# A change to a kernel

A Trainium2 kernel in Tile. Each change is traced through the code before it is run; then its result is given, and at the end why.

## The inputs

From the reference program:

~~~python
D_MODEL = 2048
BATCH = 1
SEQ = 256
DEPTH = 1
DEC_BATCH = 8
DEC_SEQ = 8
PAST_LEN = 2048
PAGE_SIZE = 128
DH_A = 128
H_A = (D_MODEL // 2) // DH_A
W_A = H_A * DH_A
H_IDX = 16
D_IDX = 64
TOPK_MAX = 256
Q_BLOCK = 32
DK_B = 128
DV_B = 128
H_B = (D_MODEL // 4) // DV_B
W_B = H_B * DV_B
HGRN_CHUNK = 64
DH_M = 128
H_M = (D_MODEL // 4) // DH_M
W_M = H_M * DH_M
N_MEM = 256
ROPE_THETA = 500000.0
ROPE_FRAC = 4
LN_EPS = 1e-5
RMS_EPS = 1e-6
ALPHA = (2.0 * DEPTH) ** 0.25
BETA = (8.0 * DEPTH) ** -0.25
IN_SPLITS = (W_A, W_A, W_A, W_A, H_IDX * D_IDX, D_IDX, H_IDX,
             H_B * DK_B, H_B * DK_B, W_B, W_B, W_M, W_M)
N_IN = sum(IN_SPLITS)
kernel_name = "hymba_dsa_hgrn2_memxattn_step"
~~~

The reference program's inputs, by name, type and shape:

~~~text
x_prompt: float32 [1, 256, 2048]
x_sample: float32 [8, 8, 2048]
mem_prompt: float32 [1, 256, 2048]
cache_k: float32 [1, 160, 128, 8, 128]
cache_v: float32 [1, 160, 128, 8, 128]
cache_idx_k: float32 [1, 160, 128, 64]
state_hgrn: float32 [1, 8, 4, 128, 128]
cache_mem_k: float32 [1, 8, 256, 4, 128]
cache_mem_v: float32 [1, 8, 256, 4, 128]
page_table: int32 [8, 16]
w_in: float32 [1, 2048, 8272]
lb_logits: float32 [2, 512]
hgrn_norm_g: float32 [1, 128]
w_mem_k: float32 [1, 2048, 512]
w_mem_v: float32 [1, 2048, 512]
w_out: float32 [1, 2048, 2048]
ln_g: float32 [1, 2048]
ln_b: float32 [1, 2048]
~~~

## The kernel

This version passes the check below. Parts that the changes do not touch are left out, as marked.

~~~python
import math
from contextlib import ExitStack
import numpy as np
import concourse.bass as bass
import concourse.tile as tile
from concourse import mybir
from concourse._compat import with_exitstack
F32 = mybir.dt.float32
F32R = mybir.dt.float32r
BF = mybir.dt.bfloat16
I32 = mybir.dt.int32
U8 = mybir.dt.uint8
AF = mybir.ActivationFunctionType
OP = mybir.AluOpType
AX = mybir.AxisListType
ALPHA = 2.0 ** 0.25
LN_EPS = 1e-5
RMS_EPS = 1e-6
NEG = -1e30
FLOOR = -3e38
TINY = 1e-30
QS = 128 ** -0.5
NS, NT = 64, 320
PAST = 2048
HALF = 1032
PROJECTIONS = ["ikw", "iq", "aq", "ak", "av", "b0", "b1", "g0", "b2", "g1", "b3", "mem", "mq", "g3", "g2"]
PAGES = ["K0", "K1", "K2", "V0", "V1", "K3", "V2", "V3", "XK0", "XK1", "XV0", "XV1"]
DEFER = (0,)
MIX = [(1, 2), (1, 4), (1, 6), (2, 0)]
KORDER = (0, 2, 4, 6, 12, 14, 8, 10)
RES = 7
PACE = 4.8
HOMES = 5
EARLY = [(2, 1), (2, 3), (2, 5), (2, 6), (2, 7)]
PATIENCE = 9.0
SOON = 0.4
LAG = 1.5
LAG2 = 0.8
VISIT_WAIT = 9.0
HASTE = 2.0
CALM = 4.0
IDLE = 3.0
LOOK = 3
TABLES = {AF.Exp: "exp_ln", AF.Ln: "exp_ln", AF.Silu: "silu", AF.Sqrt: "sqrt"}
EXP_LN = 6
PORT = ("tensor_tensor", "tensor_add", "tensor_sub", "tensor_mul", "scalar_tensor_tensor", "tensor_scalar", "tensor_copy",
        "tensor_tensor_scan")
GROUPS = [(b, hp, 64 * b + 32 * hp) for b in range(2) for hp in range(2)]
LEVELS = [64, 32, 16, 8, 4, 2, 1]
LOW = {2: 192, 3: 224, 4: 256, 5: 304, 6: 352, 7: 400}
class Plan:
    LAT = {"PE": 0.25, "ACT": 0.3, "DVE": 0.2, "POOL": 0.15, "DMA": 0.2}
    def __init__(self):
        self.t = dict.fromkeys(("PE", "ACT", "DVE", "POOL", "SP", "DMA", "HW"), 0.0)
        self.w, self.r, self.by, self.slots, self.now = {}, {}, {}, {}, 0.0
        self.split, self.skip, self.pinned = set(), set(), set()
        self.before, self.port = {k: set() for k in self.t}, []
    def key(self, ap):
        n = ap.tensor.name
        return (n, ap.offset) if n in self.split else n
    def slot(self, tag, bufs, name):
        live = self.slots.setdefault(tag, [])
        if len(live) >= bufs:
            old = live[0] if tag in ("wh", "wl") else min((x for x in live if x not in self.pinned), key=self.last)
            live.remove(old)
            self.w[name] = self.last(old)
        live.append(name)
    def last(self, k):
        return max(self.w.get(k, 0.0), self.r.get(k, 0.0))
    def until(self, k):
        return math.inf if k in self.pinned else self.last(k)
    def slot_free(self, tag, bufs):
        live = self.slots.get(tag, [])
        return 0.0 if len(live) < bufs else sorted(self.until(k) for k in live)[len(live) - bufs]
    def n_free(self, tag, bufs):
        return bufs - sum(self.until(k) > self.now for k in self.slots.get(tag, []))
    def avail(self, ap):
        return self.w.get(self.key(ap), 0.0)
    def run(self, eng, cost, outs, ins, port=False):
        ko = [self.key(a) for a in outs]
        ki = [self.key(a) for a in ins]
        t = max([self.t[eng], self.now]
                + [self.w.get(k, 0.0) for k in ki if k not in self.skip and self.by.get(k) != eng]
                + [self.last(k) for k in ko if self.by.get(k) != eng])
        if eng != "PE" and t == self.t[eng] and not self.before[eng].isdisjoint(ki):
            t += 0.11
        if eng == "DVE" and port:
            for a, b in self.port:
                if a <= t < b - 0.1:
                    t = b - 0.1
        if eng == "POOL" and port:
            self.port = self.port[-5:] + [(t, t + cost)]
        self.before[eng] = set(ko)
        self.t[eng] = end = t + cost
        for k in ki:
            self.r[k] = max(self.r.get(k, 0.0), end)
        for k in ko:
            self.w[k] = end + self.LAT[eng]
            self.by[k] = eng
    def dma(self, q, out, in_):
# ... lines 101 to 106 left out
        else:
            t = max(t, self.avail(in_))
        self.t[q] = t
        if q != "POOL":
# ... lines 111 to 122 left out
class Engine:
    def __init__(self, plan, name, raw):
        self.plan, self.name, self.raw, self.tables, self.shape = plan, name, raw, None, (128, 128)
    def __getattr__(self, op):
        f = getattr(self.raw, op)
        plan, eng = self.plan, self.name
        def call(*a, **k):
# ... lines 130 to 150 left out
    def load_set(self, name):
        if name and name != self.tables:
            self.tables = name
            if name == "exp_ln":
                nc = self.raw.bass
                self.raw.add_instruction(mybir.InstLoadActFuncSet(
                    act_func_set_id=EXP_LN, name=nc.get_next_instruction_name(), engine=mybir.EngineType.Activation))
            self.plan.t["ACT"] = max(self.plan.t["ACT"], self.plan.now) + 1.3
    def cost(self, op, outs, ins, n):
        if self.name == "PE":
# ... lines 161 to 174 left out
            return turn + 2 * max(0.109, n / 1200 + 0.002) * (0.5 if shape[0] == 64 else 1)
        scalars = sum(math.prod(x.shape[1:]) == 1 for x in ins) if n > 1 else 0
        sb = all(x.space != bass.MemoryType.PSUM for x in outs + ins)
        if self.name == "ACT":
            return ((112 if sb else 62) + n) / 1200 + 0.09 * scalars + (0.1 if len(outs) > 1 else 0)
# ... lines 180 to 190 left out
        return (66 + n * f) / 960 + 0.055 * scalars
def need(*aps, ps=1, lag=0.0, visit=0.0):
    return (aps, ps, lag, visit)
@with_exitstack
def hymba_step(ctx: ExitStack, tc: tile.TileContext, I, O):
    nc = tc.nc
    plan = Plan()
    PE, ACT, DVE, POOL, SP = (Engine(plan, n, e) for n, e in (
        ("PE", nc.tensor), ("ACT", nc.scalar), ("DVE", nc.vector), ("POOL", nc.gpsimd), ("SP", nc.sync)))
    pool = ctx.enter_context(tc.tile_pool(name="sb", bufs=1))
    psum = ctx.enter_context(tc.tile_pool(name="ps", bufs=1, space=bass.MemoryType.PSUM))
    ctx.enter_context(tc.manual_schedule())
    uid = [0]
    BUFS = {"t": 17, "s8": 10, "pg": 5, "bp": 2, "wr": 3, "wh": 4, "wl": 4, "S": 3, "row": 4, "mA": 2, "mB": 2, "pj": 2}
    def new(shape, tag, dt=F32, p=None):
        uid[0] += 1
        bufs = BUFS.get(tag, 1)
        t = (p or pool).tile(shape, dt, name=f"{tag}_{uid[0]}", tag=tag, bufs=bufs)
        plan.slot(tag, bufs, t.tensor.name)
        if tag in ("t", "bp"):
            live[t.tensor.name] = [tag, 1]
        return t
    live = {}
    def keep(t):
        if t.tensor.name in live:
            live[t.tensor.name][1] += 1
    def free(*ts):
        for t in ts:
            e = live.get(t.tensor.name)
            if e:
                e[1] -= 1
                if e[1] == 0:
                    del live[t.tensor.name]
    def has_room(k, tag="t", spare=0):
        return sum(e[0] == tag for e in live.values()) + k + spare <= BUFS[tag]
    def room(k, tag="t", spare=0):
        while not has_room(k, tag, spare() if callable(spare) else spare):
            yield
    def const(shape, name, dt=F32):
        return pool.tile(shape, dt, name=name, tag=name, bufs=1)
    def T(cols=NT, dt=F32):
        return new([128, cols], "t", dt)
    def T8():
        return new([128, 8], "s8")
    held = {"mA": 0, "mB": 0, "w": 0}
    def hold(shape, which):
        if which in held:
            held[which] += 1
        return new(shape, which, F32, psum)
    def n_free(which):
        return min(plan.n_free(which, 2), 2 - held[which])
    def PS(shape, which=None, dt=F32):
        if which is None:
            fa, fb = [(held[w] == 2, plan.slot_free(w, 2)) for w in ("mA", "mB")]
            which = "mA" if fa <= fb else "mB"
        return new(shape, which, dt, psum)
    def TT(op, out, a, b):
        n = math.prod(out.shape[1:])
        d = max(plan.t["DVE"], plan.now) + (66 + n) / 960 + hold_dve[0]
        p = max(plan.t["POOL"], plan.now) + (170 + 2.0 * n) / 960
        (DVE if d <= p else POOL).tensor_tensor(out, a, b, op=op)
    outq = []
    hold_dve = [0.0]
    def spare():
        return 0 if AQ else 0
    def store(dst, src):
        keep(src)
        outq.append((dst, src))
# ... lines 259 to 272 left out
    one = const([128, 1], "one")
# ... lines 274 to 276 left out
    maskb = const([128, HALF], "maskb", BF)
    early, stacked = new([128, 2880], "cat0"), new([128, 2240], "cat1", F32R)
    plan.split |= {early.tensor.name, stacked.tensor.name}
    plan.skip |= {xh.tensor.name, xl.tensor.name, avS.tensor.name}
    acc_, w1_, m64_, wnat = (early[:, a:b] for a, b in ((2048, 2432), (2432, 2688), (2688, 2752), (2752, 2784)))
    ecb = T(256)
    e16, cb = ecb[:, 0:128], ecb[:, 128:256]
# ... lines 284 to 290 left out
    done = set()
    IQ, AQ, AK, AV, BX, MQ, GT = {}, {}, {}, {}, {}, {}, {}
    st = {}
    sh_idx = [i ^ 8 if i < 16 else i for i in range(32)]
    sh_main = [i ^ 16 for i in range(32)]
    def rope(ps, idx):
        c, s = tabi if idx else (tabm[:, 0, :], tabm[:, 1, :])
        sh, x = T(), T()
        DVE.stream_shuffle(sh, ps, sh_idx if idx else sh_main)
        DVE.tensor_mul(x, ps, c)
        TT(OP.mult, sh, sh, s)
        return x, sh
# ... lines 303 to 319 left out
    def ev_ikw(ps):
        sh, x, ik, wsb = T(), T(), T(), T()
        DVE.stream_shuffle(sh[0:64], ps[0:64], sh_idx)
        DVE.tensor_mul(x[0:64], ps[0:64], tabi[0][0:64])
        ACT.copy(wsb[64:80], ps[64:80])
        DVE.tensor_mul(sh[0:64], sh[0:64], tabi[1][0:64])
        DVE.tensor_add(ik[0:64], x[0:64], sh[0:64])
        DVE.tensor_add(ik[64:128], x[0:64], sh[0:64])
        st["ik"], st["wsb"] = ik, wsb
        store(O["ikT"], ik[0:64])
        free(sh, x)
        done.add("ikw")
    def ev_aq(h):
        def f(ps):
            x, sh = rope(ps, False)
            AQ[h] = T(256)
            r = h // 4 * 16 + h % 2 * 8
            TT(OP.add, st["qpad"][:, :, h, r:r + 8], x[:, 256:320].rearrange("p (b t) -> p b t", b=8),
               sh[:, 256:320].rearrange("p (b t) -> p b t", b=8))
            TT(OP.add, AQ[h], x[:, 0:256], sh[:, 0:256])
            free(x, sh)
            done.add(("aq", h))
        return f
    def ev_ak(h):
        def f(ps):
            x, sh = rope(ps, False)
            TT(OP.add, x, x, sh)
            AK[h] = x
            free(sh)
            ACT.copy(akS[:, h, :], x[:, 256:320])
            store(O["kT"][h], x)
            done.add(("ak", h))
        return f
    def ev_av(h):
        def f(ps):
            AV[h] = T()
            ACT.copy(AV[h], ps)
            store(O["vT"][h], AV[h])
            done.add(("av", h))
        return f
    def ev_b(key):
        def f(ps):
            BX[key] = T()
            ACT.copy(BX[key], ps)
            done.add(key)
        return f
    def ev_mq(h):
        def f(ps):
            MQ[h] = st["mq", h] = T()
            ACT.copy(MQ[h], ps)
            keep(MQ[h])
            done.add(("mq", h))
        return f
    def pad_queries():
        yield from wait(("mq", 0))
        yield from room(1, "bp")
        st["mqpad"] = x = new([128, 8, 4, 32], "bp")
        POOL.memset(x, 0.0)
        for h in range(4):
            yield from wait(("mq", h))
            q = st.pop(("mq", h))
            yield need(q, ps=0)
            ACT.copy(x[:, :, h, 8 * h:8 * h + 8], q[:, 256:320].rearrange("p (b t) -> p b t", b=8))
            free(q)
        done.add("mqpad")
    cat_seen = {}
    cat_left = {("s", c): 5 if c < 8 else 2 if c < 12 else 4 for c in range(16)}
    cat_left.update({("p", c): 2 for c in range(16)})
    def cat_tile(c):
        if "cat" not in st:
            st["cat"] = [new([128, n, NT], f"cat{i}") for i, n in enumerate((9, 7))]
            plan.split.update(t.tensor.name for t in st["cat"])
        return st["cat"][c // 9][:, c % 9, :]
    def cat_put(c, part, cols, src, eng=None):
        out = cat_tile(c)[:, cols]
        if src.ndim > 2:
            out = out.rearrange("p (b q) -> p b q", b=src.shape[1])
        cat_left["p" if part == "p" else "s", c] -= 1
        if (c, part) in cat_seen:
            DVE.tensor_mul(out, out, src)
        else:
            cat_seen[c, part] = 1
            (eng or DVE.tensor_copy)(out, src)
    late = []
    def ev_gate(c, flush):
        def f(ps):
            GT[c] = T()
            ACT.copy(GT[c], ps)
            if flush:
                for g in sorted(GT):
                    ACT.activation(GT[g], GT[g], AF.Silu)
                gates = dict(GT)
                GT.clear()
                bg.insert(0, [gate(c, gates), None])
# ... lines 414 to 416 left out
    def gate(c, gates):
        for g, t in sorted(gates.items()):
            yield need(t, ps=0)
            cat_put(g, "p", slice(0, 256), t[:, 0:256])
            if g < 12:
                cat_put(g, "s", slice(256, 320), t[:, 256:320])
            else:
                for q in range(2):
                    s = slice(256 + 32 * q, 288 + 32 * q)
                    cat_put(g, ("s", q), s, t[:, s])
            free(t)
        done.add(("gate", c))
    wspec = []
    def add_T(src, evac, cols=128, nk=8):
        for k0 in range(0, 16, nk):
            wspec.append(dict(kind="T", k0=k0, nk=nk, n=nk * cols, cols=cols, nq=nk // 2, evac=evac,
                              src=src[:, k0:k0 + nk, :].rearrange("p a c -> p (a c)")))
    wt = I["wt"]
    def add_block(kind, i):
        nk = 2 if (kind, i) in (("ikw", 0), ("iq", 0)) else 8
        if kind == "ikw":
            add_T(I["wik"], ev_ikw, 80, nk)
        elif kind == "mem":
            for k in range(16):
                wspec.append(dict(kind="mem", k=k, n=1024, nq=2, src=I["wm"][:, k, :]))
        else:
            base, ev = {"iq": (32, ev_iq), "aq": (0, ev_aq), "ak": (8, ev_ak), "av": (16, ev_av), "mq": (56, ev_mq),
                        "bf": (44, None), "bq": (40, None), "bi": (48, None), "g": (24, None)}[kind]
            if kind == "g":
# ... lines 446 to 458 left out
    def add_wo(n, k, ms, acc, ref=None):
        wspec.append(dict(kind="wo", nch=n, k=k, n=1024, nq=2, ms=ms, acc=acc, ref=ref, res=False, fin=(), stop=(),
                          src=I["wo"][n, :, k:k + 2, :].rearrange("p a c -> p (a c)")))
    rest = [(n, k) for n in DEFER for k in range(0, 8, 2)]
    def add_rest():
        n, k = rest.pop(0)
        add_wo(n, k, (2,), "rest")
        wspec[-1]["fin"] = (2,) if k == 6 else ()
    last = (8, 10, 12, 14, 0, 2, 4, 6)
    early_k = list(last[-HOMES:])
    def add_kept(k):
        add_wo(3, k, (0,), "main")
        wspec[-1]["res"] = True
# ... lines 472 to 500 left out
    WR, WH, WL = {}, {}, {}
    def load_w(i):
        s = wspec[i]
        WR[i] = s["home"] if "home" in s else new([128, 1024], "wr")
        SP.dma_start(WR[i][:, 0:s["n"]], s["src"])
        if s["kind"] == "mem":
            s["raw"] = T(256)
            SP.dma_start(s["raw"], I["memT"][:, s["k"], :])
# ... lines 509 to 517 left out
        raw = WR[i][:, w * j:w * j + w]
# ... lines 519 to 549 left out
    PG = {}
    def page(e):
        return SP.value_load(ptab[0:1, e:e + 1])
    in_s = set()
    def page_tag(n):
        if n > nunit + LOOK:
            return None
        if (len(PG) - len(in_s) + ("q" in st) + ("more" in st) + ci_live(0) < BUFS["pg"]
                and plan.slot_free("pg", BUFS["pg"]) <= plan.now + 0.2):
            return "pg"
        ahead = sum(kind == "K" and u == 0 for kind, _, u in punits[nunit:n + 1])
        if (len(S) + len(in_s) + ci_live(1) + ahead + sum(("r", m) in st for m in range(2)) < BUFS["S"]
                and plan.slot_free("S", BUFS["S"]) <= plan.now + 0.2):
            return "S"
        return None
    numbers = {}
    def number(n, b, j):
        p, u = punits[n][1:]
        return page((2 * p + b) * 16 + 2 * u + j)
    def numbers_ahead():
        for m in range(npg, npg + 2):
            n, b = divmod(m, 2)
            if n < len(punits) and punits[n][0] in "KV":
                for j in range(2):
                    if (n, b, j) not in numbers:
                        numbers[n, b, j] = number(n, b, j)
                        return
# ... lines 577 to 590 left out
    def pair(x, hp):
        return x.rearrange("p (a b c) -> p b a c", a=2, b=2)[:, hp]
    S, PTt, VACC, RS = {}, {}, {}, {}
    def key_scores(p, u, ps):
        c = 512 * (u // 2)
        plan.pinned.discard(ps.tensor.name)
        ACT.activation(S[p][:, c:c + 512], ps, AF.Copy, scale=QS)
        if u == 7:
            done.add(("K", p))
        return
        yield
# ... lines 602 to 604 left out
        plan.pinned.difference_update(t.tensor.name for t in tl)
# ... lines 606 to 673 left out
    def loaded(n):
        return all((n, b) in PG and plan.avail(PG[n, b]) <= plan.now for b in range(2))
# ... lines 676 to 688 left out
    def half_soon():
        if half >= len(wspec) or half not in WH:
            return False
        p = part_of(half, quarter)
        if p >= len(WH[half]):
            return False
        t = max(plan.avail(WH[half][p]), plan.avail(WL[half][p]))
        if wspec[half]["kind"] == "T" and not wspec[half]["k0"] and not quarter:
            t = max(t, plan.slot_free("pj", 2)) if len(pending) < 2 else 1e9
        return t < plan.now + SOON if wspec[half]["kind"] == "T" else half_ready(half, quarter)
    bg = []
    def wait(*keys):
        while not all(k in done for k in keys):
            yield
    def idle(eng, margin):
        while plan.t[eng] > plan.now + margin:
            yield
    def ci_live(k):
        return sum([0, 1, 1, 1][p] == k and ("ci", p) in st for p in range(4))
    def idx_load():
        pages = I["ci"].rearrange("(n r) c -> n r c", r=64)
        t = -9.0
        for sp in range(2):
# ... lines 712 to 715 left out
            for c in range(2):
                for f in (1, 0):
                    for p in (2 * sp, 2 * sp + 1):
                        parts = []
                        j = 8 * f + 4 * c
                        while plan.now < t + PACE:
                            yield
                        yield from idle("POOL", 1.5)
# ... lines 724 to 740 left out
    def idx_head():
        yield from wait("ikw", "setup")
        ik, wsb = st["ik"], st["wsb"]
        st["wpad"] = wpad = [T(256) for _ in range(2)]
# ... lines 745 to 748 left out
        ps = PS([128, 64])
# ... lines 750 to 755 left out
        for sp in range(2):
# ... lines 757 to 766 left out
        for sp in range(2):
            st["nk", sp] = nk = new([128, 16], f"nk{sp}")
            for a in range(2):
                for j in range(2):
                    b = 4 * sp + 2 * a + j
                    ACT.copy(nk[64 * j:64 * j + 64, 8 * a:8 * a + 8],
                                     ik[64 * j:64 * j + 64, 256 + 8 * b:264 + 8 * b])
        free(ik)
    def turn():
        q, t = quanta[0], plan.now
        while quanta[0] == q and plan.now < t + 1.0:
            yield
    def idx_sample():
        yield from wait(*[("iq", i) for i in range(8)], "wnat")
        hold_dve[0] = 4
        wpad = [w.rearrange("p (b f c) -> p b f c", b=4, f=2) for w in st["wpad"]]
        q = st["q"]
        yield from room(2, "bp")
        qh, ql = new([128, 8, 16, 8], "bp", F32R), new([128, 8, 16, 8], "bp", F32R)
        ACT.copy(qh, q)
        DVE.tensor_sub(ql, q, qh.bitcast(F32))
        del st["q"]
        qh = qh.rearrange("p b h t -> p b (h t)")
        qlr = ql.rearrange("p b h t -> p b (h t)")
        arena = st["arena"]
        sc = arena[:, 0:HALF]
        steps = [(sp, c, f, a) for sp in range(2) for c in range(2) for f in (1, 0) for a in range(2)]
        more = new([128, 2048], "pg")
        plan.split.add(more.tensor.name)
        st["more"] = 1
        slots = [t[:, 512 * i:512 * i + 512] for t in (early, more) for i in range(4)]
        used = [0]
        def relu_slot(n):
            used[0] += 1
            return slots[used[0] % 8][:, 0:n]
        def sums(sp, rs):
            for c in sorted({c for c, f in rs}):
                ps = PS([128, 512], "va")
                for f in (1, 0):
                    for g in range(4):
                        PE.matmul(ps[32 * g:32 * g + 32, :], wpad[sp][:, g, f, :], rs[c, f][g], start=f == 1, stop=f == 0)
                d = sc[:, 512 * c:512 * c + 512]
                if sp:
                    DVE.tensor_add(d, d, ps)
                else:
                    ACT.copy(d, ps)
        def new_tokens():
            v = stacked[:, 2048:2112].rearrange("p (s a j c) -> p s a j c", s=2, a=2, j=2)
            for sp in range(2):
                raw = st["nk", sp].rearrange("p (a c) -> p a c", a=2)
                for j in range(2):
                    own, other = slice(64 * j, 64 * j + 64), slice(64 - 64 * j, 128 - 64 * j)
                    ACT.copy(v[own, sp, :, j], raw[own])
                    DVE.tensor_sub(v[other, sp, :, j], raw[own], v[own, sp, :, j].bitcast(F32))
            yield need(ql, qh, v[0:64, 1, :, 1], v[64:128, 1, :, 0], lag=2.5)
            t = plan.now
            while plan.now < t + 1.0:
                yield
            ps = PS([128, 8, 8])
            for b in range(8):
                k = stacked[:, 2048 + 8 * b:2056 + 8 * b]
                PE.matmul(ps[:, b, :], qh[:, b], k, start=True, stop=False)
                PE.matmul(ps[:, b, :], qlr[:, b], k, start=False, stop=True)
            ACT.activation(early[:, 2784:2848], ps.rearrange("p b t -> p (b t)"), AF.Relu)
        def new_sums():
            r, ps = early[:, 2784:2848], PS([128, 8])
            for sp in range(2):
                for g in range(4):
                    c = 8 * (4 * sp + g)
                    PE.matmul(ps[32 * g:32 * g + 32, :], wpad[sp][:, g, 1, :], r[:, c:c + 8], start=sp == 0, stop=sp == 1)
            DVE.tensor_add(sc[:, 1024:HALF], ps, tail8)
        def stack(k):
            sp, c, f, a = steps[k]
            raw = st["ci", 2 * sp + a][:, 1024 * f + 512 * c:1024 * f + 512 * c + 512]
            kk = [stacked[:, 512 * (2 * (k % 2) + j):512 * (2 * (k % 2) + j) + 512] for j in range(2)]
            for j in range(2):
                own, other = slice(64 * j, 64 * j + 64), slice(64 - 64 * j, 128 - 64 * j)
                ACT.copy(kk[j][own], raw[own])
                DVE.tensor_sub(kk[j][other], raw[own], kk[j][own].bitcast(F32))
            if (c, f) == (1, 0):
                plan.pinned.discard(st["ci", 2 * sp + a].tensor.name)
                del st["ci", 2 * sp + a]
            return kk
        def keys_in(k):
            if k >= len(steps):
                return True
            sp, c, f, a = steps[k]
            x = st.get(("gathered", 2 * sp + a, c, f))
            return x is not None and all(plan.avail(a) <= plan.now for a in x)
        yield from new_tokens()
        while not keys_in(0):
            yield
        kk = stack(0)
        rs, full = {}, None
        for k, (sp, c, f, a) in enumerate(steps):
            n = kk[0].shape[-1]
            yield need(ql, qh, *kk, ps=2, lag=LAG2)
            pd = [PS([128, 512]), PS([128, 512])]
            for j in range(2):
                b = 4 * sp + 2 * a + j
                PE.matmul(pd[j][:, 0:n], qh[:, b], kk[j], start=True, stop=False)
                PE.matmul(pd[j][:, 0:n], qlr[:, b], kk[j], start=False, stop=True)
            if full:
                sums(*full)
                if (sp, c) == (0, 1):
                    new_sums()
                full = None
            r = rs.setdefault((c, f), [])
            for j in range(2):
                r.append(relu_slot(n))
                if j == 0 or plan.t["ACT"] < plan.t["DVE"] + 0.5:
                    ACT.activation(r[-1], pd[j][:, 0:n], AF.Relu)
                else:
                    DVE.tensor_scalar(r[-1], pd[j][:, 0:n], 0.0, None, op0=OP.max)
            if a == 1 and f == 0:
                full, rs = (sp, rs), {}
            while not keys_in(k + 1):
                yield
            if k + 1 < len(steps):
                kk = stack(k + 1)
                yield
        yield need(*[x for r in full[1].values() for x in r], ps=1)
        sums(*full)
        del st["more"]
        free(ql, qh, *st.pop("wpad"))
        done.add("idxdone")
        yield from wait("pbias")
        yield from topk_sample(sc, arena)
    def topk_sample(sc, arena):
        w1 = arena[:, HALF:2 * HALF]
        L = arena[:, 2 * HALF:2 * HALF + 256]
# ... lines 898 to 903 left out
        yield from room(3)
        other, c1, c2, s8 = T(256), T(256), T(256), T8()
        DVE.stream_shuffle(other, L, [i ^ 16 for i in range(32)])
        DVE.tensor_tensor(c1, L, other[:, ::-1], op=OP.is_ge)
        DVE.tensor_tensor(c2, L, other[:, ::-1], op=OP.is_gt)
        DVE.tensor_sub(c2, c2, c1)
        DVE.scalar_tensor_tensor(c1, c2, hflag, c1, op0=OP.mult, op1=OP.add)
        yield from idle("DVE", 0.3)
        DVE.tensor_scalar(c2, c1, -3e38, 3e38, op0=OP.mult, op1=OP.add)
        DVE.tensor_add(c2, c2, L)
        DVE.tensor_reduce(s8[:, 0:1], c2, axis=AX.X, op=OP.min)
        DVE.scalar_tensor_tensor(c2, L, s8[:, 0:1], c1, op0=OP.is_equal, op1=OP.mult)
        DVE.tensor_reduce(s8[:, 1:2], c2, axis=AX.X, op=OP.add)
        free(other, c1, c2)
        yield from idle("DVE", 0.3)
        yield from room(1, "bp")
# ... lines 920 to 931 left out
    def idx_prompt():
        ik = st["ik"]
        cuts = ((0, 128), (128, 384))
        for i in range(0, 8, 2):
            yield from wait(("iq", i), ("iq", i + 1))
            yield need(IQ[i], IQ[i + 1], ik, ps=4, lag=LAG)
            d = [PS([128, 384], w) for w in ("mA", "mA", "mB", "mB")]
# ... lines 939 to 975 left out
    def probs(h):
        cat_tile(0)
        i, a = (0, 1728 + 384 * h) if h < 3 else (1, 384 * h - 1152)
        return st["cat"][i].rearrange("p a b -> p (a b)")[:, a:a + 384]
    def attn_scores():
        yield from wait("pbias", "idxdone")
        for h in range(8):
            yield from wait(("aq", h), ("ak", h))
            yield from room(2)
            yield need(AQ[h], AK[h], pbias)
# ... lines 986 to 1009 left out
    def attn_values():
        for h in range(8):
            yield from wait(("probs", h), ("av", h))
            yield need(AV[h])
            avn = new([128, 2, 128], "avn")
# ... lines 1015 to 1029 left out
    def new_keys(p):
        yield from wait(("ak", 7))
        while p not in S:
            yield
        yield need(akS, st["qpad"], visit=VISIT_WAIT)
        ps = PS([128, NS])
# ... lines 1036 to 1042 left out
        yield need(ps, ps=0)
# ... lines 1044 to 1046 left out
    def soft(p):
        yield from wait(("K", p), ("new", p), "topk", "masks")
        Sp = S[p]
        mx, rs = T8(), new([128, 4], "s8")
# ... lines 1051 to 1059 left out
        ps = PS([128, 8])
# ... lines 1061 to 1063 left out
        DVE.tensor_tensor_reduce(out=Sp[:, PAST:], in0=Sp[:, PAST:], in1=bm[:, 48 - 16 * p:112 - 16 * p], scale=1.0,
                                 scalar=FLOOR, op0=OP.add, op1=OP.max, accum_out=mx[:, 4:5])
        DVE.tensor_reduce(mx[:, 5:6], mx[:, 0:5], axis=AX.X, op=OP.max)
        DVE.tensor_scalar(mx[:, 6:7], mx[:, 5:6], -1.0, None, op0=OP.mult)
        yield need(mx, ps=0)
        ACT.activation(Sp, Sp, AF.Exp, bias=mx[:, 6:7], accum_out=rs[:, 0:1])
        if p:
            yield from wait(("vdone", p - 1))
        RS[p] = rs
        yield need(Sp)
# ... lines 1074 to 1081 left out
        ps = PS([128, 128])
# ... lines 1083 to 1087 left out
    def extract(p):
# ... lines 1089 to 1093 left out
        del VACC[p], PTt[p]
        yield from wait(("gate", 7))
        yield need(*o)
        ps = PS([128, 4, 128])
# ... lines 1098 to 1112 left out
        yield need(s8, ps=0)
        ACT.activation(P, ps, AF.Exp, bias=s8[:, 1:2], scale=QS, accum_out=s8[:, 2:3])
        yield need(P, ps=0)
# ... lines 1116 to 1132 left out
        ps = PS([128, 4, 128])
# ... lines 1134 to 1139 left out
    def cross_prompt(h):
        yield from wait("mem", ("mq", h), "attn")
        yield need(MQ[h], st["mkT"][h])
        ps = PS([128, 2, 256])
# ... lines 1144 to 1149 left out
        P = [T(256), T(256)]
        yield need(s8, ps=0)
# ... lines 1152 to 1154 left out
        yield need(P[1], ps=0)
# ... lines 1156 to 1177 left out
    def blocks(x, n, odd):
        return x.rearrange("p (a two b) -> p a two b", two=2, b=n)[:, :, odd, :]
    def calm():
        while max(plan.t[e] for e in ("DVE", "POOL", "ACT")) > plan.now + CALM:
            yield
    def hgrn():
        lb, olb = lbt[:, 8:12], lbt[:, 12:16]
        yield from wait("idxdone", "pbias", "masks")
        for h in range(4):
            yield from wait(("bf", h), ("bq", h), ("bi", h))
            f, q, bi = BX.pop(("bf", h)), BX.pop(("bq", h)), BX.pop(("bi", h))
            yield from room(2, "bp")
# ... lines 1190 to 1225 left out
            def decay(li):
                x, n, Lv = xs_[li], xs_[li].shape[1], LEVELS[li]
                Gv = G[:, 0:n].rearrange("p (a b) -> p a b", b=2 * Lv)
                Dv = x.rearrange("p (a b) -> p a b", b=2 * Lv)
                mid = Gv[:, :, Lv - 1:Lv].to_broadcast([128, n // (2 * Lv), Lv])
                TT(OP.subtract, Dv[:, :, Lv:], Gv[:, :, Lv:], mid)
                TT(OP.subtract, Dv[:, :, 0:Lv], mid, blocks(Gk[:, 0:n], Lv, 0))
            def weigh(li):
                x, n, Lv = xs_[li], xs_[li].shape[1], LEVELS[li]
                TT(OP.mult, blocks(x, Lv, 1), blocks(q[:, 0:n], Lv, 1), blocks(x, Lv, 1))
# ... lines 1236 to 1248 left out
            A = PS([128, 512])
            plan.pinned.add(A.tensor.name)
            def score(x, j, s0, t, o):
                w = math.prod(t.shape[1:])
                PE.matmul(A[32 * j:32 * j + 32, o:o + w], x[:, s0:s0 + 32], t, start=True, stop=True)
# ... lines 1254 to 1277 left out
            def pair_of(x):
                return x.rearrange("p (c t) -> p c t", c=2)
# ... lines 1280 to 1317 left out
            yield need(kd, ps=0)
            TT(OP.mult, kd, kd, kk)
            free(G, kk)
            yield from calm()
            yield from room(1, spare=spare)
# ... lines 1323 to 1370 left out
            free(S1, q)
            oT, sq = at, x
            ACT.copy(oT, po)
            ACT.activation(sq, po, AF.Square)
            for a in range(2):
                yield need(vx, kS)
                ps = PS([128, 4, 128])
                PE.matmul(ps, kS[:, 0:128], vx[:, 4 * a:4 * a + 4, :], start=True, stop=False)
                PE.matmul(ps, kS[:, 128:256], vx[:, 4 * a:4 * a + 4, :], start=False, stop=True)
                for b in range(4):
                    e = 1 + 4 * a + b
                    DVE.scalar_tensor_tensor(S0[:, 4 * a + b, :], S0[:, 4 * a + b, :], eG[:, e:e + 1], ps[:, b, :],
                                             op0=OP.mult, op1=OP.add)
            store(O["ss"][h], S0)
            free(S0, vx, kS)
            yield from room(1, spare=spare)
            yield need(sq)
            ps = PS([128, NT])
            PE.matmul(ps, onesm, sq, start=True, stop=True)
            y = T()
            ACT.activation(y, ps, AF.Ln, bias=eps[:, 0:1])
            ACT.activation(y, y, AF.Exp, scale=-0.5)
            DVE.scalar_tensor_tensor(sq, ps, eps[:, 0:1], y, op0=OP.add, op1=OP.mult)
            TT(OP.mult, sq, sq, y)
            DVE.scalar_tensor_tensor(sq, sq, 3.0, y, op0=OP.subtract, op1=OP.mult)
            free(y)
            yield need(sq, ps=0)
            DVE.scalar_tensor_tensor(oT, oT, ngt, sq, op0=OP.mult, op1=OP.mult)
            yield from wait("attn")
            cat_put(8 + h, "p", slice(0, 256), oT[:, 0:256])
            cat_put(8 + h, "s", slice(256, 320), oT[:, 256:320])
            free(oT, sq)
    split_t = {}
    def split():
        yield from wait("lastT0")
        while ("K", 3) not in done or ("soft", 3) not in done:
            yield
        catS = st["catS"] = new([128, 16, 128], "qpad", F32R)
# ... lines 1409 to 1411 left out
        todo += [("s", k) for k in range(8)]
        while todo:
            e = next((e for e in todo if cat_left[e] == 0 and (e[0] == "s" or e[1] < 8 or "lastT" in done)), None)
            if e is None:
# ... lines 1416 to 1428 left out
            split_t[e] = max(plan.t[n] for n in ("DVE", "POOL") if plan.t[n] > was[n]) + 0.12
            while min(plan.t["DVE"], plan.t["POOL"]) > plan.now + 2.0:
                yield
        done.add("split")
# ... lines 1433 to 1435 left out
    def part_of(i, q):
        return q * wspec[i].get("parts", 2) // wspec[i]["nq"]
    def half_ready(i, q):
# ... lines 1439 to 1441 left out
        p = part_of(i, q)
        if p >= len(WH[i]) or max(plan.avail(WH[i][p]), plan.avail(WL[i][p])) > plan.now:
            return False
        if s["kind"] == "T":
            return s["k0"] or q or sum(e[0] is not ev_ikw for e in pending) < 2 and plan.slot_free("pj", 2) <= plan.now
        if s["kind"] == "mem":
            if s["k"] == q == 0:
                held["mB"] = 2
                if pending or max(plan.slot_free("pj", 2), plan.slot_free("mB", 2)) > plan.now \
                        or min(plan.n_free("pj", 2), plan.n_free("mB", 2)) < 2:
                    return False
            return max(plan.avail(s["mh"]), plan.avail(s["ml"])) <= plan.now
        if (s["nch"], s["acc"]) not in pj and len(pending) > (s["acc"] == "rest" or s["nch"] > 0):
            return False
        return all(split_t.get(("s" if m == 2 else "p", s["k"] + q), 1e9) <= plan.now for m in s["ms"])
    def pe_quantum(i, q):
# ... lines 1458 to 1466 left out
        if s["kind"] == "T":
# ... lines 1468 to 1474 left out
            for k in range(2 * q, 2 * q + 2):
                K = s["k0"] + k
# ... lines 1477 to 1546 left out
    def mem_values(acc):
        st["mv"] = []
        for nt in range(2):
            r = []
            for a in range(2):
                t = T(256)
                (ACT.copy if a else DVE.tensor_copy)(t, acc[nt][:, 256 * a:256 * a + 256])
                store(O["mv"][128 * nt:128 * nt + 128, 256 * a:256 * a + 256], t)
                r.append(t)
            st["mv"].append(r)
    def mem_keys(acc):
        held["mB"] -= 2
        st["mkT"] = []
        for h in range(4):
            t = T(256)
            (ACT.copy if h % 2 else DVE.tensor_copy)(t, acc[h // 2][:, 256 * (h % 2):256 * (h % 2) + 256])
            store(O["mkT"][h], t)
            st["mkT"].append(t)
        done.add("mem")
# ... lines 1566 to 1583 left out
    def part(n):
        if n not in parts:
            parts[n] = new([128, 512], ("akS", "maskb")[n])[64:128]
        return parts[n]
    def out_chunk(n, ms, acc, half=None):
        wait = acc == "main" and n in DEFER
        def f(o):
            c = slice(512 * n, 512 * n + 512)
            for m, ps in zip(ms, o):
                if m < 2:
# ... lines 1594 to 1600 left out
                    continue
                if wait:
                    ACT.copy(part(n), ps[64:128])
                    DVE.tensor_add(part(n), part(n), ps[0:64])
# ... lines 1605 to 1622 left out
                if half == 1:
                    finish_sample()
        outs[f] = 2 if 2 in ms and not wait else 1
        return f
    def out_ready(f):
        return f not in outs or ("r", outs[f]) in st and not later_in
# ... lines 1629 to 1632 left out
        DVE.bn_aggr(out=s[:, 0:2], in_=st["bn"][:, m])
# ... lines 1634 to 1647 left out
        DVE.bn_aggr(out=s[0:64, 0:2], in_=bn[0:64])
# ... lines 1649 to 1662 left out
    plan.split.update(t.tensor.name for t in raws + his + los + xs)
# ... lines 1664 to 1667 left out
    def load_first(i):
        k = slice(4 * (i // 4), 4 * (i // 4) + 4)
        src = (I["wik"], wt[32])[i % 2][:, k, :]
        WR[i] = wspec[i]["home"]
        SP.dma_start(WR[i], src.rearrange("p a c -> p (a c)"))
    def prep_first(i):
        prep(i, 0)
        WH[i + 2], WL[i + 2] = WH[i], WL[i]
    def x_pair(a):
        return xs[a // 3][:, 2 * (a % 3):2 * (a % 3) + 2, :]
    def load_x(a):
        SP.dma_start(x_pair(a), I["xT"][:, 2 * a:2 * a + 2, :])
    def split_x(a):
        k = slice(2 * a, 2 * a + 2)
        ACT.copy(xh[:, k, :], x_pair(a))
        DVE.tensor_sub(xl[:, k, :], x_pair(a), xh[:, k, :].bitcast(F32))
# ... lines 1684 to 1686 left out
    for _ in range(20):
# ... lines 1688 to 1707 left out
    def setup():
# ... lines 1709 to 1723 left out
        done.add("setup")
        yield from wait(("iq", 0))
        st["qpad"] = new([128, 8, 8, 32], "qpad")
        for i in range(8):
# ... lines 1728 to 1730 left out
    def masks():
        yield from wait("idxdone")
        yield from room(2, "bp")
        cm = [new([128, 1024], "bp"), new([128, 1024], "bp")]
# ... lines 1735 to 1757 left out
    last_T = max(i for i, e in enumerate(wspec) if e["kind"] == "T")
    n_in = sum(e["kind"] != "wo" for e in wspec)
    nw, npg, nunit, half, quarter, nprep, npart = 18, 0, 0, 0, 0, 16, 0
    def background():
        rank = {"idx_load": 0, "idx_sample": 1, "idx_prompt": 1, "attn_scores": 2, "hgrn": 1, "xsoft": 1,
                "xextract": 1, "extract": 1, "key_scores": 0, "split": 1, "soft": 0, "attn_values": 1}
        for e in sorted(bg, key=lambda e: rank.get(e[0].__name__, 2)):
            for _ in range(4):
                if max(plan.t["DVE"], plan.t["ACT"]) > plan.now + (4, 3.5, 2)[int(rank.get(e[0].__name__, 2))]:
                    break
                if e[1]:
                    if not met(e[1]):
                        break
                    if e[1][3] and nunit < len(punits) and plan.now < asked.setdefault(e[0], plan.now) + e[1][3]:
                        break
                if not resume(e) or e[1] is None:
                    break
    asked = {}
    def met(want):
        deps, nps, lag, _ = want
        return all(plan.avail(a) + lag <= plan.now for a in deps) and (not nps or n_free("mA") + n_free("mB") >= nps)
    def resume(e):
        asked.pop(e[0], None)
        try:
            e[1] = next(e[0])
        except StopIteration:
            bg.remove(e)
            return False
        return True
    def join_visit():
        for e in list(bg):
            if e[1] and e[1][3] and met(e[1]):
                resume(e)
    def loads():
        nonlocal nw, npg
        while True:
            if plan.t["SP"] > plan.now + 0.5:
                return
# ... lines 1796 to 1798 left out
            if nw < len(wspec) and nw < half + 5 and plan.slot_free("wr", 3) <= plan.now + 1 and nw - nprep < 3 \
# ... lines 1800 to 1802 left out
                continue
            if outq and plan.avail(outq[0][1]) <= plan.now:
                dst, src = outq.pop(0)
                SP.dma_start(dst, src)
                free(src)
                continue
            if later_in and plan.t["DMA"] < plan.now + IDLE:
                dst, src = later_in.pop(0)
                SP.dma_start(dst, src)
                continue
            n, b = divmod(npg, 2)
            if half > 46 and n < len(punits) and page_tag(n) and plan.t["DMA"] < plan.now + 4:
                load_pages(n, b)
# ... lines 1816 to 1827 left out
    def prep_ready(i, j):
# ... lines 1829 to 1831 left out
        if s.get("res") and not spare_w and not ("split" in done and ("r", 2) in st and ("vdone", 3) in done):
            return False
        if plan.avail(WR[i]) > plan.now:
            return False
        if s.get("res") and kept.index(i) < HOMES:
            return True
        if s.get("acc") == "rest":
            return j or has_room(2, "bp")
        if held["w"] == 4:
            return False
        busy = plan.slots.get("wh", [])
        return (len(busy) < 4 or plan.last(busy[0]) <= plan.now) and (j or prep_room(i))
    def prep_room(i):
        return wspec[i]["kind"] != "mem" or has_room(2)
    while half < len(wspec) or bg or outq or later_in or pending or nunit < len(punits):
        plan.now = max(plan.now, plan.t["PE"])
        loads()
# ... lines 1849 to 1882 left out
def _layout(inp):
# ... lines 1884 to 1914 left out
    def tables(half):
        inv = (500000.0 ** (-np.arange(half) / half)).astype(f)
        ang = pos[None, :] * inv[:, None]
        return np.cos(ang).astype(f), np.sin(ang).astype(f)
# ... lines 1919 to 1945 left out
    for i, L in enumerate(LEVELS[2:] + [0]):
# ... lines 1947 to 1949 left out
        u8[:, LOW[i + 2] - 192:LOW[i + 2] - 192 + 3 * w] = np.tile(m, 3)
    e = np.zeros((128, 2, 2, 2, 128), f)
    for k in range(128):
        q2, hf, sp, tt = (k // 32) % 2, (k // 16) % 2, (k // 8) % 2, k % 8
# ... lines 1954 to 1964 left out
_OUT = {
# ... lines 1966 to 1968 left out
def kernel(**inputs):
# ... lines 1970 to 1973 left out
    I = {k: nc.dram_tensor("in_" + k, v.shape, mybir.dt.from_np(v.dtype), kind="ExternalInput").ap()
         for k, v in arrays.items()}
    O = {k: nc.dram_tensor("out_" + k, s, F32, kind="ExternalOutput").ap() for k, s in _OUT.items()}
# ... lines 1977 to 1991 left out
~~~

## The check

Each version is built for the chip and then run in the instruction-level simulator with its race detector on. The run must end, and the outputs must be finite and agree with the reference within bounds. A version can fail by a data race, a semaphore race, a deadlock, NaN or inf, wrong values, a read of memory that it has not written, or a refusal by the build. The simulator fills memory that was never written with NaN and refuses most reads of bytes that still belong to an earlier tile. Tile gives a tile its slot at its first write; tiles of one tag take their slots in the order in which the code first writes them, while other ready work may be reordered; a deadlock over slots is found when the kernel is built. The race detector takes semaphore waits and drains, with what follows from them, as order. Queue order serves between TensorE's matmuls and transposes, except in the row-tile case below; on another engine it does not order a compute instruction's write after an earlier compute instruction's read, whatever the distance. It also counts as data races, when nothing orders them, two engines on one PSUM bank and 32-partition quadrant, reads included; two matmuls from different row tiles of one tiling mode into one bank and quadrant; and two Pool instructions in which different Q7 cores both read or both write the same 16 partitions, the cores being counted from each operand's start partition. A wait on an engine's compute instruction covers its earlier compute instructions. Most reads of SBUF or PSUM bytes last written under another tensor's name are refused, padding included.

## Change 1, to the kernel above

~~~diff
--- before.py
+++ after.py
@@ -37,6 +37,7 @@
 LAG = 1.5
 LAG2 = 0.8
 VISIT_WAIT = 9.0
+GRACE = 1.0
 HASTE = 2.0
 CALM = 4.0
 IDLE = 3.0
@@ -72,8 +73,8 @@
     def slot_free(self, tag, bufs):
         live = self.slots.get(tag, [])
         return 0.0 if len(live) < bufs else sorted(self.until(k) for k in live)[len(live) - bufs]
-    def n_free(self, tag, bufs):
-        return bufs - sum(self.until(k) > self.now for k in self.slots.get(tag, []))
+    def n_free(self, tag, bufs, margin=0.0):
+        return bufs - sum(self.until(k) > self.now - margin for k in self.slots.get(tag, []))
     def avail(self, ap):
         return self.w.get(self.key(ap), 0.0)
     def run(self, eng, cost, outs, ins, port=False):
@@ -237,8 +238,8 @@
         if which in held:
             held[which] += 1
         return new(shape, which, F32, psum)
-    def n_free(which):
-        return min(plan.n_free(which, 2), 2 - held[which])
+    def n_free(which, margin=0.0):
+        return min(plan.n_free(which, 2, margin), 2 - held[which])
     def PS(shape, which=None, dt=F32):
         if which is None:
             fa, fb = [(held[w] == 2, plan.slot_free(w, 2)) for w in ("mA", "mB")]
@@ -371,7 +372,7 @@
             done.add(("mq", h))
         return f
     def pad_queries():
-        yield from wait(("mq", 0))
+        yield from wait(("mq", 0), "states")
         yield from room(1, "bp")
         st["mqpad"] = x = new([128, 8, 4, 32], "bp")
         POOL.memset(x, 0.0)
@@ -785,7 +786,6 @@
         qh, ql = new([128, 8, 16, 8], "bp", F32R), new([128, 8, 16, 8], "bp", F32R)
         ACT.copy(qh, q)
         DVE.tensor_sub(ql, q, qh.bitcast(F32))
-        del st["q"]
         qh = qh.rearrange("p b h t -> p b (h t)")
         qlr = ql.rearrange("p b h t -> p b (h t)")
         arena = st["arena"]
@@ -811,22 +811,12 @@
                 else:
                     ACT.copy(d, ps)
         def new_tokens():
-            v = stacked[:, 2048:2112].rearrange("p (s a j c) -> p s a j c", s=2, a=2, j=2)
-            for sp in range(2):
-                raw = st["nk", sp].rearrange("p (a c) -> p a c", a=2)
-                for j in range(2):
-                    own, other = slice(64 * j, 64 * j + 64), slice(64 - 64 * j, 128 - 64 * j)
-                    ACT.copy(v[own, sp, :, j], raw[own])
-                    DVE.tensor_sub(v[other, sp, :, j], raw[own], v[own, sp, :, j].bitcast(F32))
-            yield need(ql, qh, v[0:64, 1, :, 1], v[64:128, 1, :, 0], lag=2.5)
-            t = plan.now
-            while plan.now < t + 1.0:
-                yield
+            yield need(q[0:64, :, 14, :], q[64:128, :, 15, :], st["nk", 1], lag=2.5)
             ps = PS([128, 8, 8])
             for b in range(8):
-                k = stacked[:, 2048 + 8 * b:2056 + 8 * b]
-                PE.matmul(ps[:, b, :], qh[:, b], k, start=True, stop=False)
-                PE.matmul(ps[:, b, :], qlr[:, b], k, start=False, stop=True)
+                sp, a, j = b // 4, b // 2 % 2, b % 2
+                r = slice(64 * j, 64 * j + 64)
+                PE.matmul(ps[:, b, :], q[r, b].rearrange("p h t -> p (h t)"), st["nk", sp][r, 8 * a:8 * a + 8], start=True, stop=True)
             ACT.activation(early[:, 2784:2848], ps.rearrange("p b t -> p (b t)"), AF.Relu)
         def new_sums():
             r, ps = early[:, 2784:2848], PS([128, 8])
@@ -854,13 +844,14 @@
             x = st.get(("gathered", 2 * sp + a, c, f))
             return x is not None and all(plan.avail(a) <= plan.now for a in x)
         yield from new_tokens()
+        del st["q"]
         while not keys_in(0):
             yield
         kk = stack(0)
         rs, full = {}, None
         for k, (sp, c, f, a) in enumerate(steps):
             n = kk[0].shape[-1]
-            yield need(ql, qh, *kk, ps=2, lag=LAG2)
+            yield need(ql, qh, *kk, ps=2, lag=LAG2 if k else 2.5)
             pd = [PS([128, 512]), PS([128, 512])]
             for j in range(2):
                 b = 4 * sp + 2 * a + j
@@ -1383,6 +1374,8 @@
                                              op0=OP.mult, op1=OP.add)
             store(O["ss"][h], S0)
             free(S0, vx, kS)
+            if h == 3:
+                done.add("states")
             yield from room(1, spare=spare)
             yield need(sq)
             ps = PS([128, NT])
@@ -1775,7 +1768,7 @@
     asked = {}
     def met(want):
         deps, nps, lag, _ = want
-        return all(plan.avail(a) + lag <= plan.now for a in deps) and (not nps or n_free("mA") + n_free("mB") >= nps)
+        return all(plan.avail(a) + lag <= plan.now for a in deps) and (not nps or n_free("mA", GRACE) + n_free("mB", GRACE) >= nps)
     def resume(e):
         asked.pop(e[0], None)
         try:
~~~

### Trace

1. Hunks in order.
- `GRACE = 1.0`: new constant.
- `Plan.n_free` gains `margin`: planner arithmetic for PSUM tags `mA`, `mB`.
- The local `n_free` passes `margin` on.
- `pad_queries` also waits for `"states"`: moves the `mqpad` tile (tag `bp`, 2 slots) and its Pool memset later.
- `del st["q"]` leaves its place after the `qh`/`ql` split: the count for tag `pg`.
- `new_tokens` is rewritten. The copies and subtractions into `stacked[:, 2048:2112]` go. Sixteen F32R matmuls over 128 partitions become eight matmuls over 64 partitions, reading `q` and `st["nk", sp]`, writing one PSUM tile `ps` of [128, 8, 8].
- `del st["q"]` returns after `new_tokens`.
- The first `need` of the steps loop gets lag 2.5.
- `hgrn` adds `"states"` at `h == 3`.
- `met` uses `GRACE`.

2. `GRACE`. A slot counts as busy while `until(k) > now - 1.0`, so a generator resumes up to 1.0 later. Can it starve? Pinned tiles gave `inf` before and still do; unpinned tiles have finite `until`, so only `plan.now` must advance. The lines that advance it are left out. The other callers, `plan.n_free("pj", 2)` and `plan.n_free("mB", 2)`, keep `margin=0.0`. It changes the emission order.

3. The new matmuls, operands. `qh` is `new([128, 8, 16, 8], "bp", F32R)` and `ACT.copy(qh, q)` copies from `q`, so `q` is [128, 8, 16, 8]. `q[r, b]` is [64, 16, 8], flattened to [64, 128]: K = 64, M = 128. `nk` is `new([128, 16], ...)`, fp32, and the slice is [64, 8]. The output `ps[:, b, :]` is [128, 8]. Both operands use the same `r`, so they start on the same partition, 0 or 64. The Trainium skill, "TensorE: Matmul & The Clock Gate", says the row position of a tile follows the start partition of `lhsT` and `rhs` and must be 0, 32, 64 or 96. Both values are legal. The allocation of `q` and its dtype lie in left-out lines; `DVE.tensor_sub(ql, q, qh.bitcast(F32))` treats it as plain fp32. Shapes agree, and nothing printed calls for a refusal.

4. Are the bytes written? The loop in `idx_head` writes `nk[64*j:64*j+64, 8*a:8*a+8]` for both `a` and both `j`, which is the whole [128, 16] tile for each `sp`, with `b = 4*sp + 2*a + j`. The new decode `b // 4, b // 2 % 2, b % 2` inverts that: b = 5 gives sp 1, a 0, j 1, and 4 + 0 + 1 = 5. For `q`, the old `ACT.copy(qh, q)` read all of it, so every byte has a writer under that name before this point. No unwritten read arises here.

5. Values. The old code put the high part of the key on `own` and the low part on `other`, and contracted `qh` and `ql` over all 128 partitions. That equals q·k only if `q` holds the same 64 values in both halves: (qh + ql)·(k_hi + k_lo). The new code contracts one half of `q` with the full fp32 key, which `ev_ikw` writes to both `ik[0:64]` and `ik[64:128]`. Under that layout the products match. `ev_iq` is left out, so the duplication is inferred from the old arithmetic alone.

6. PSUM placement of the eight matmuls. `ps = PS([128, 8, 8])` is 64 fp32, 256 bytes per partition, one tile in one 2 KiB bank. By trip:
- b = 0: rows 0–63, bytes 0–31.
- b = 1: rows 64–127, bytes 32–63.
- b = 2: rows 0–63, bytes 64–95.
- b = 5: rows 64–127, bytes 160–191.
- b = 7: rows 64–127, bytes 224–255.

M = 128, so each output covers partitions 0–127, all four quadrants of that bank. All eight have the shape K = 64, M = 128, hence one tiling mode, and the row tile alternates on every trip.

7. Does anything order b = 0 and b = 1? The columns are disjoint, so there is no data dependency between them. They are adjacent on the TensorE queue: nothing but the next matmul is emitted in the loop. Their waits on the writers of `q` and `nk`, which are not TensorE instructions of this loop, give no wait on matmul 0; `nk0` and `q` are complete before either. Tile keeps two engines apart on a bank but gives two TensorE instructions queue order only. The Trainium skill, "PSUM — Partial Sum Buffer", states that different row tiles cannot access one bank at the same time, that software must synchronise them, and that two such writes into one bank and quadrant raise the collision error from four fp32 columns up. Here each writes eight. The check names this case: queue order does not serve across row tiles. The body of `call` is left out; the cost line with `shape[0] == 64` is planner timing and emits no wait. The old matmuls spanned all 128 rows, one row tile, so the pattern is new. Seven adjacent pairs collide, the first being b = 0 with b = 1, on any schedule.

8. Accumulation bits. Each matmul has `start=True, stop=True`, clearing bits over the bank but leaving data, and nothing accumulates. `ACT.activation(early[:, 2784:2848], ps...)` reads all 64 columns on 128 partitions, each written once.

9. The removed block. Its writes to `stacked[:, 2048:2112]` had the old matmuls as the only printed readers; `stack` uses columns 0–2047. The lag on `ql`, `qh` moves to trip k = 0 of the loop, and Tile supplies the real waits on those tiles from the matmul reads.

10. Lifetime of `q`. `page_tag` counts `("q" in st)` against `BUFS["pg"]`, and the deletion now follows its last reader. But `more = new([128, 2048], "pg")` is now taken while `q` still counts, one more live `pg` tile than before out of 5. Whether `plan.slot` evicts `q` there depends on left-out `idx_load` lines. Tile releases a tile after all its accessors, so the worst outcome is a build-time slot cycle, which the printed lines do not show.

11. `"states"`. `pad_queries` now starts after `free(S0, vx, kS)` of head 3. `hgrn` reaches that line after waiting for `"idxdone"`, `"pbias"`, `"masks"` and the b projections; its wait on `"attn"` in earlier heads does not name `"mqpad"` in any printed line. The `MQ` tiles of tag `t` stay kept longer, up to four of 17, which tightens `room(...)` in `hgrn`. A stall in the planner loop is conceivable, yet no printed count reaches 17.

12. Weighing. Steps 10 and 11 leave possible build-time stalls with no printed evidence. Steps 3 to 5 close shape, unwritten-read and value concerns. Step 7 is certain once the kernel builds: matmuls from row tiles 0 and 64 write the same bank and quadrants back to back with no semaphore between them. The forecast is a data race reported at the second matmul of `new_tokens`.

Verdict before the run: it fails with a data race (chance of passing: 6 in 100).

### Result

The version failed with a data race.

~~~text
PsumBankConflict: PSUM bank conflict (core 0): PE WRITE(mA_187_1268) and the earlier PE WRITE(mA_187_1268) both use PSUM bank 4, partitions 0-31, and nothing orders them: the earlier instruction is PE instruction #544 and engine PE is only synchronized with PE instructions through #538. PSUM collision: two Tensor Engine matmuls from different row tiles (stationary operands at SBUF partitions 0 and 64, tiling mode 64x128) write the same PSUM bank quadrant (partitions 0-127 and 0-127) without ordering. The PE array runs different row tiles of one tiling mode concurrently; on trn2 this is NRT error 1004 (PSUM_COLLISION) at 4 or more fp32 columns per matmul and silently wrong sums at 1-2 columns.
Prior Instruction I-1269 :  PE Matmult wait:S[Activation_49]>=74 out=[dt.float32@mA_187_1268_set:[[64, 128], [1, 8]]] in=[dt.float32@nk0_72_521_set:[[16, 64], [1, 8]], dt.float32@pg_36_315_set:[[1024, 64], [1, 128]]] start_tensor_calc=True stop_tensor_calc=True tile_size=(64, 128) tile_position=(0, 0) 
Current Instruction I-1270 :  PE Matmult out=[dt.float32@mA_187_1268_set+8:[[64, 128], [1, 8]]] in=[dt.float32@nk0_72_521_set+1024:[[16, 64], [1, 8]], dt.float32@pg_36_315_set+65664:[[1024, 64], [1, 128]]] start_tensor_calc=True stop_tensor_calc=True tile_size=(64, 128) tile_position=(64, 0) 
~~~

## Trying a fix

Step 7 of the trace found this fault. Instructions I-1269 and I-1270, at tile positions (0, 0) and (64, 0), are b = 0 and b = 1, both writing `mA_187_1268` in bank 4. A repair must give each row tile its own bank, since regrouping the trips still leaves one unordered boundary.

~~~diff
--- before.py
+++ after.py
@@ -812,11 +812,13 @@
                     ACT.copy(d, ps)
         def new_tokens():
-            yield need(q[0:64, :, 14, :], q[64:128, :, 15, :], st["nk", 1], lag=2.5)
-            ps = PS([128, 8, 8])
+            yield need(q[0:64, :, 14, :], q[64:128, :, 15, :], st["nk", 1], ps=2, lag=2.5)
+            ps = [PS([128, 4, 8]), PS([128, 4, 8])]
             for b in range(8):
                 sp, a, j = b // 4, b // 2 % 2, b % 2
                 r = slice(64 * j, 64 * j + 64)
-                PE.matmul(ps[:, b, :], q[r, b].rearrange("p h t -> p (h t)"), st["nk", sp][r, 8 * a:8 * a + 8], start=True, stop=True)
-            ACT.activation(early[:, 2784:2848], ps.rearrange("p b t -> p (b t)"), AF.Relu)
+                PE.matmul(ps[j][:, b // 2, :], q[r, b].rearrange("p h t -> p (h t)"), st["nk", sp][r, 8 * a:8 * a + 8], start=True, stop=True)
+            out = early[:, 2784:2848].rearrange("p (c j t) -> p j c t", c=4, j=2)
+            for j in range(2):
+                ACT.activation(out[:, j], ps[j], AF.Relu)
         def new_sums():
             r, ps = early[:, 2784:2848], PS([128, 8])
~~~

Each PSUM tile now receives four matmuls from one row tile, and two live tiles never share a bank, so queue order serves within each. With b = 2c + j, the two activations fill columns 8b to 8b + 7 as `new_sums` reads them. One more PSUM slot is live, as with the existing `pd` pair. The risks are a slot cycle if an accumulator holds a slot, and a later fault behind the first; both look small. Chance of passing: 83 in 100.

The patched version passed the check.

The patched version passed. Simulated only, not run on a chip, it cures the fault: each bank now takes matmuls from one row tile, and queue order serves within it. It gives up a second PSUM slot for this step and one shared activation, which becomes two. "A repair must give each row tile its own bank" is too strong: a wait between the row tiles would also do. No run tested the patch without `ps=2`, so that argument is not proven necessary.

## Why change 1 failed

Different row tiles of one tiling mode must not write one PSUM bank and quadrant unordered, even at disjoint columns. The rule stands in the message and in the Trainium skill, "PSUM — Partial Sum Buffer". Before the change each matmul contracted over all 128 partitions, a single row tile, so queue order served. A chip would be harmed (not run): message and skill agree on error 1004 from four fp32 columns.

The trace in hindsight. Step 7 decided it, on step 6's PSUM placement: one bank, all four quadrants, one tiling mode and alternating row tiles. One sentence of step 2 is false: it says that the lines that advance `plan.now` are left out, but the main loop prints `plan.now = max(plan.now, plan.t["PE"])`; only any further advance, in the left-out rest of that loop, is not shown. The forecast did not rest on it. Step 9 is also wrong to call the old matmuls the only printed readers of `stacked[:, 2048:2112]`: the removed `DVE.tensor_sub` lines read `v[own, sp, :, j]` too. They went with the same block, so nothing rests on it. The message settles step 3's guess: `q` is `dt.float32`, in `pg_36_315`, with rows of 1024 elements, 8 × 16 × 8. The kernel built and ran, so the build-time stalls raised in steps 10 and 11 did not occur. Step 5 inferred the duplicated halves of `q` without `ev_iq`; the patched version contracts the same halves and passed, which supports it. Steps 7 and 10 leaned on left-out lines: `call`, `idx_load`.

To carry over. When a change shrinks a matmul's contraction to 64 partitions and puts the operands at different start partitions, such as 0 and 64, check whether matmuls from different row tiles of one tiling mode, adjacent or not, write one PSUM bank and 32-partition quadrant with no wait or explicit drain between them. Disjoint columns do not separate row tiles of one tiling mode; order such writes with a wait or an explicit drain, or give each row tile its own bank.
